# A change to a kernel

A Trainium2 kernel in raw Bass. Each change is traced through the code before it is run; then its result is given, and at the end why.

## The inputs

From the reference program:

~~~python
D_MODEL = 2048
BATCH = 1
SEQ = 256
DEPTH = 2
DEC_BATCH = 1
DEC_SEQ = 32
PAST_LEN = 256
CHUNK = 64
N_MIXERS = 2
N_LRU_LAYERS = (DEPTH + 1) // 2
N_POOL_LAYERS = DEPTH // 2
D_RNN = D_MODEL
LRU_HEADS = 8
LRU_BLOCK = D_RNN // LRU_HEADS
CONV_WIDTH = 4
LRU_C = 8.0
POOL_WINDOWS = (2, 4, 8, 16)
POOL_GROUPS = 4
POOL_GROUP_DIM = D_MODEL // POOL_GROUPS
POOL_STATE = max(POOL_WINDOWS) - 1
MOE_GROUPS = 4
MOE_EXPERTS_PER_GROUP = 4
N_EXPERTS = MOE_GROUPS * MOE_EXPERTS_PER_GROUP
MOE_TOP_K = 2
D_EXPERT = 512
DEEPNORM_ALPHA = (2.0 * DEPTH) ** 0.25
DEEPNORM_BETA = (8.0 * DEPTH) ** -0.25
LN_EPS = 1e-5
kernel_name = "hawk_pool_hmoe_stream_step"
F32 = jnp.float32
~~~

The reference program's inputs, by name, type and shape:

~~~text
x_prompt: float32 [1, 256, 2048]
x_sample: float32 [1, 32, 2048]
state_lru_h: float32 [1, 1, 2048]
state_lru_conv: float32 [1, 1, 3, 2048]
state_pool: float32 [1, 1, 15, 2048]
lru_w_in: float32 [1, 2048, 4096]
lru_conv_w: float32 [1, 4, 2048]
lru_conv_b: float32 [1, 2048]
lru_w_a: float32 [1, 8, 256, 256]
lru_b_a: float32 [1, 8, 256]
lru_w_x: float32 [1, 8, 256, 256]
lru_b_x: float32 [1, 8, 256]
lru_lambda: float32 [1, 2048]
lru_w_out: float32 [1, 2048, 2048]
pool_w: float32 [1, 4, 512, 512]
pool_scale: float32 [1, 2048]
ln_g: float32 [2, 2, 2048]
ln_b: float32 [2, 2, 2048]
moe_router_g_w: float32 [2, 2048, 4]
moe_router_g_b: float32 [2, 4]
moe_router_e_w: float32 [2, 2048, 16]
moe_router_e_b: float32 [2, 16]
moe_w_gate_up: float32 [2, 16, 2048, 1024]
moe_w_down: float32 [2, 16, 512, 2048]
~~~

## The kernel

This version passes the check below. Parts that the changes do not touch are left out, as marked.

~~~python
import numpy as np
import concourse.bass as bass
from concourse import mybir
from contextlib import ExitStack
F32 = mybir.dt.float32
F32R = mybir.dt.float32r
I32 = mybir.dt.int32
ALU = mybir.AluOpType
ACT = mybir.ActivationFunctionType
AX = mybir.AxisListType
D = 2048
KD = D // 128
TP, TS = 256, 32
T = TP + TS
TILES = [(0, 128), (128, 128), (256, 32)]
HEADS = 8
CW = 4
TG = TP + TS + CW - 1
SEAM = TP + CW - 2
UX = TG + CW - 1
NG, NE = 4, 4
FE = 512
KF = FE // 128
W = 96
ES = 64
MORE = (T - 1) // ES
FLAT = NG - 1
WINS = NG + MORE
OUTSIDE = float(1 << 20)
PW = 15
PT = TS + PW
ALPHA = 4.0 ** 0.25
EPS = 1e-5
NSLOT, SLOT = 6, 4096
# ... lines 35 to 42 left out
PARTS_CHUNK = SLOT // PART
PARTS_WIN = PER_WIN * PARTS_CHUNK
PARTS_OUT = N_OUT * PARTS_CHUNK
PARTS_HEAD = 2 * PARTS_CHUNK
PARTS_LRU = HEADS * PARTS_HEAD
XLO_SPLIT = 10
# ... lines 49 to 61 left out
NV = 2 + 2 * NE
# ... lines 63 to 65 left out
OUT_STEP = (16, 32)
V_CW, V_CB, V_BA, V_BX, V_LAM, V_LNG, V_LNB, V_SCALE, V_H0, V_CONV0 = 0, 4, 5, 6, 7, 8, 12, 16, 17, 18
def parts_base(l):
    return PARTS_LRU + PARTS_OUT + l * NG * PARTS_WIN
def slot_of(n):
    return (n + SLOT0) % NSLOT
def dmas_of(n):
    return 2 if n < C_OUT and n % 3 == 2 else 1
# ... lines 74 to 80 stand in the diff
    def start(self, i, per):
        self.i, self.per, self.n = i, per, 0
    def __call__(self, ins):
        self.n += 1
        ins.then_inc(self.sem, 1)
# ... lines 86 to 88 left out
def encoder_step(nc, A, O):
    ctx = ExitStack()
    with ctx:
        def sb(name, shape, dt=F32):
            return ctx.enter_context(nc.sbuf_tensor(name, shape, dt))
        def sem(name):
            return ctx.enter_context(nc.semaphore(name))
# ... lines 96 to 98 left out
        xT = sb("xT", [128, KD, T])
# ... lines 100 to 102 left out
        xtok = sb("xtok", [128, 3, D])
        arena = sb("arena", [128, 12 * TG])
        prmT = sb("prmT", [128, 24 * KD])
        wrT = sb("wrT", [128, 2, 20, KD])
        brow = sb("brow", [20, 2])
        lgT = sb("lgT", [20, T])
        ident = sb("ident", [128, 128])
        ones = sb("ones", [128, 128])
        place = sb("place", [128, T])
        share = sb("share", [128, 32])
        before = sb("before", [128, 128])
# ... lines 114 to 122 left out
        cst = sb("cst", [128, KD, 8])
        cstT = sb("cstT", [128, 128])
# ... lines 125 to 127 left out
        sp = [sb(f"sp{i}", [128, KD]) for i in range(4)]
        tiny = sb("tiny", [128, 1])
# ... lines 130 to 138 stand in the diff
        gate4 = sb("gate4", [128, 3, 4])
        les = sb("les", [128, 3, 4])
# ... lines 141 to 151 left out
        src_now = sb("src_now", [128, 1], I32)
        dst_now = sb("dst_now", [128, 2], I32)
        gslot = sb("gslot", [128, NE])
# ... lines 155 to 160 left out
        ps = ctx.enter_context(nc.psum_tensor("ps", [128, 8, 512], F32))
# ... lines 162 to 167 left out
        with nc.sbuf_tensor("work", [128, NPART * PART], F32) as work:
            pass
        whi = sb("whi", [128, NPART, PART], F32R)
        with nc.sbuf_tensor("xsel", [128, KD * NE * ES], F32) as xsel_f:
# ... lines 172 to 174 left out
        xsel = carve(xsel_f, 0, KD, NE * ES)
# ... lines 176 to 184 left out
        members = carve(work, 2788, 3, NG + NG * NE)
        rslot = carve(work, 2848, NE)
        last_block = carve(work, 3584, 512)
        Gh = members[:, :, 0:NG]
        th = carve(arena, 0, FE)
        P = carve(arena, FE, 3, WINS * W)
        XS, ZS = xtok[0:W, 0, :], xtok[0:W, 1, :]
# ... lines 192 to 197 stand in the diff
        prow_out = arena[0:PT, 0:D]
        UC, GG, GS, TR, TX, AA = [carve(arena, i * 2 * TG, 2, TG) for i in range(6)]
        TL = carve(sqm, 0, 2, TG)
        sq_last = [sqm[:, 0:T], sqm[:, T:2 * T], uext[:, 0, 0:T], uext[:, 1, 0:T]]
        sq_of = {0: [arena[:, i * T:(i + 1) * T] for i in range(KD - 4)] + sq_last, 2: sq_last * (KD // 4)}
# ... lines 203 to 208 left out
        prm_in, wr_in, pst_in, brow_in = sem("prm_in"), sem("wr_in"), sem("pst_in"), sem("brow_in")
# ... lines 210 to 219 left out
        tr_act = {i: sem(f"tr_act{i}") for i in (0, 1, 2)}
# ... lines 221 to 224 left out
        ri_read, decay_ready, q_ready, mult_ready = sem("ri_read"), sem("decay_ready"), sem("q_ready"), sem("mult")
# ... lines 226 to 228 left out
        z_ready = {i: sem(f"z_ready{i}") for i in (0, 2)}
        sq_ready = {i: sem(f"sq_ready{i}") for i in (0, 2)}
        sq_used = sem("sq_used")
        sums_copied = sem("sums_copied")
# ... lines 233 to 240 stand in the diff
        lg_done = [sem(f"lg_done{i}") for i in two]
# ... lines 242 to 252 left out
        x_out = [sem(f"x_out{i}") for i in two]
        P_ready = [sem(f"P_ready{i}") for i in two]
        gate_ready = [sem(f"gate_ready{i}") for i in two]
        slots_full = [sem(f"slots_full{i}") for i in two]
        src_ready = [sem(f"src_ready{i}") for i in two]
# ... lines 258 to 260 left out
        xsel_even = [sem(f"xsel_even{i}") for i in two]
        xsel_odd = [sem(f"xsel_odd{i}") for i in two]
        act_turned = [sem(f"act_turned{i}") for i in two]
        kept = [sem(f"kept{i}") for i in two]
# ... lines 265 to 270 left out
        rows_out = [sem(f"rows_out{i}") for i in two]
# ... lines 272 to 275 left out
        ln_row_in = sem("ln_row_in")
        back_in, back_turned, x_odd = sem("back_in"), sem("back_turned"), sem("x_odd")
        cst_done, cstT_full, cstT_ready = sem("cst_done"), sem("cstT_full"), sem("cstT_ready")
        pst_full, pst_copied = sem("pst_full"), sem("pst_copied")
# ... lines 280 to 439 left out
        def _(eng):
            for l in two:
                eng.dma_start(arena[l * KD:(l + 1) * KD, 0:512],
                              A["moe_router_g_w"][l].rearrange("(k p) g -> k (p g)", p=128)).then_inc(wr_in, 16)
                eng.dma_start(arena[l * KD:(l + 1) * KD, 512:2560],
                              A["moe_router_e_w"][l].rearrange("(k p) g -> k (p g)", p=128)).then_inc(wr_in, 16)
# ... lines 446 to 448 left out
            def rows(v, src):
                r0, q = (v % 8) * KD, v // 8
                eng.dma_start(prow[r0:r0 + src.shape[0], q, :], src).then_inc(prm_in, 16)
# ... lines 452 to 461 left out
            def evacuate_x(which, to_feature, part):
                for n in part:
                    if n % 2 and which == 0:
                        continue
                    i, q = n // 4, n % 4
                    t0, m = TILES[i]
                    eng.wait_ge(tr_full[which], n + 1)
# ... lines 469 to 478 stand in the diff
            evacuate_x(0, True, range(12))
            def high_part(p):
                n, at = ((p // PARTS_HEAD) * 3 + (p % PARTS_HEAD) // PARTS_CHUNK if p < PARTS_LRU else
                         C_OUT + (p - PARTS_LRU) // PARTS_CHUNK), p % PARTS_CHUNK
                if at == 0:
# ... lines 484 to 487 left out
            eng.wait_ge(tr_act[0], 6)
            eng.wait_ge(tr_dve[0], 6)
            for q in range(4):
                eng.activation(yhi[:, 4 * q:4 * q + 4, :], xT[:, 4 * q:4 * q + 4, :], ACT.Copy).then_inc(xs_hi, 1)
                high_part(q)
            for a in range(2):
                eng.wait_ge(init_tr, 1 + a)
                eng.activation(wrT[:, :, a * 10:a * 10 + 10, :].rearrange("p l j k -> p j l k"),
                               ps[:, 4 + a, 0:320].rearrange("p (j l k) -> p j l k", j=10, l=2), ACT.Copy).then_inc(init_cp, 1)
# ... lines 497 to 500 left out
            eng.activation(prmT[:, 0:336], ps[:, 7, 0:336], ACT.Copy).then_inc(init_cp, 1)
            def high_of_y(q):
                eng.activation(yhi[:, 4 * q:4 * q + 4, :], yT[:, 4 * q:4 * q + 4, :], ACT.Copy).then_inc(yhi_ready, 1)
            for h in range(HEADS):
# ... lines 505 to 530 left out
                for b in range(2):
# ... lines 532 to 534 left out
                    last = eng.activation(TX[:, b, :], ps[:, 6 + b, 0:TG], ACT.Tanh, scale=0.5,
                                          bias=half_bx[:, bass.ds(blk, 1)])
                last.then_inc(ri_read, 1)
                eng.wait_ge(ri_read, h + 2)
# ... lines 539 to 550 left out
            eng.wait_ge(head_done, HEADS + 1)
            high_of_y(3)
            def squares(n, blocks):
                for k in blocks:
                    eng.wait_ge(z_ready[n], k + 1)
# ... lines 556 to 558 left out
            for p in range(NPART, PARTS_OUT):
                high_part(PARTS_LRU + p)
# ... lines 561 to 598 stand in the diff
                    for j, o in enumerate(dst):
                        eng.dma_start(o.rearrange("(b p) -> b p", p=128), cstT[j:128:8, :]).then_inc(out_st, 16)
                else:
                    for i, name in enumerate(("ln_g", "ln_b")):
                        eng.dma_start(ln_row[i], A[name][1, 1:2, :].to_broadcast([W, D])).then_inc(ln_row_in, 16)
# ... lines 604 to 611 stand in the diff
                    last.then_inc(last_ready[l], 1)
                def spread(done):
                    eng.wait_ge(zvar_ready[l], done)
                    eng.activation(zr[0:W, :], zr[0:W, :], ACT.Sqrt).then_inc(zstd_ready[l], 1)
                def normalise(done, done_sem):
                    if l == 0:
                        eng.wait_ge(znorm_ready[l], done)
                        eng.activation(ZS, ZS, ACT.Identity, scale=zr[0:W, :], bias=zn[0:W, :]).then_inc(done_sem, 1)
                def window(w, first=False, own=False, ahead=False):
# ... lines 621 to 634 left out
                    eng.activation(spread_to[0:ES, :, :], ps[0:ES, 7, 0:NE * W].rearrange("p (e s) -> p e s", e=NE),
                                   ACT.Copy).then_inc(act_ready[l], 1)
                    for e in range(NE):
                        eng.wait_ge(parts_used, seq * PARTS_WIN + (parts0 + GU_END[e]))
                        eng.activation(th[0:ES, :], ps[0:ES, e % 2, :], ACT.Tanh, scale=0.5)
# ... lines 640 to 649 stand in the diff
                for q in range(0, PAIRS, 2):
                    even_rows(0, q)
                for w in range(FLAT):
                    window(w, first=w == 0, ahead=w < FLAT - 1)
# ... lines 654 to 661 left out
                if l == 0:
                    act_extra.append(eng.snap(n_win - NG))
                    eng.wait_ge(znorm_ready[0], n_win)
                    for q in range(2):
                        c = slice(q * 512, (q + 1) * 512)
                        eng.activation(ZS[:, c], ZS[:, c], ACT.Identity, scale=zr[0:W, :], bias=zn[0:W, :])\
                           .then_inc(rows_last[0], 1)
                    for k in range(0, KD, 2):
                        eng.wait_ge(back_turned, k + 1)
                        g, b = (V_LNG + 1) * KD + k, (V_LNB + 1) * KD + k
# ... lines 672 to 689 stand in the diff
        @block.tensor
        def _(eng):
            mm = nc.tensor.matmul
            eng.wait_ge(consts, 8)
            def transpose_x(which, to_feature, part=range(12)):
                for n in part:
                    i, q = n // 4, n % 4
                    t0, m = TILES[i]
                    if to_feature and q == 0:
                        eng.wait_ge(x_in[i], 16)
                    if n >= 4 and which == 0:
                        eng.wait_ge((tr_act if n % 2 == 0 else tr_dve)[which], (n - 4) // 2 + 1)
                    elif n >= 4:
                        eng.wait_ge(tr_act[which], n - 3)
                    for b in range(4):
                        k = 4 * q + b
                        if to_feature:
# ... lines 707 to 713 stand in the diff
            eng.wait_ge(tr_act[0], 6)
# ... lines 715 to 730 left out
            for h in range(HEADS):
                for j in range(2):
# ... lines 733 to 737 left out
                    for q in range(PARTS_CHUNK):
# ... lines 739 to 742 left out
                        for k in range(4 * q, 4 * q + 4):
                            for b in range(2):
                                at = (k % 4) * 256 + b * 128
# ... lines 746 to 756 left out
                eng.wait_ge(ri_read, h + 1)
                wv = ring_at(n)[:, 0:1024].rearrange("p (a k j) -> p a k j", a=2, k=2)
                for a in range(2):
                    for b in range(2):
                        for k in range(2):
# ... lines 762 to 767 stand in the diff
                    eng.wait_ge(ready, 4 * r + 4)
                    for j in range(4):
                        last = mm(ps[32 * j:32 * (j + 1), bank, 0:T], share[:, :], src[j], start=(r == 0),
                                  stop=(r == KD // 4 - 1), tile_position=(0, 32 * j))
                if r == KD // 4 - 1:
# ... lines 773 to 790 stand in the diff
                    for k in range(4 * q, 4 * q + 4):
# ... lines 792 to 798 stand in the diff
                    last.then_inc(parts_used, 1)
            def stay_awake(n):
# ... lines 801 to 833 stand in the diff
                    if q == 0:
                        eng.wait_ge(rows_in[l], w * 16 + 16)
                        eng.wait_ge(sel_ready[l], w * 2 + 1)
                    if q >= 2:
                        eng.wait_ge(xsel_odd[l] if q % 2 else xsel_even[l], w * (PAIRS // 2) + (q // 2))
# ... lines 839 to 845 left out
                eng.wait_ge(tr_act[1 + l], 12)
                if l == 0:
                    eng.wait_ge(cstT_ready, 1)
# ... lines 849 to 932 left out
                if l == 0:
# ... lines 934 to 944 left out
                    for k in range(KD):
                        if k >= 8:
                            eng.wait_ge(x_ready[1] if k % 2 == 0 else x_odd, k // 2 - 3)
# ... lines 948 to 954 left out
                        mm(ps[:, bank, TP:T], zk, place[:, TP:T], start=False, stop=True).then_inc(back_turned, 1)
# ... lines 956 to 960 left out
            eng.wait_ge(x_ready[1], KD // 2)
# ... lines 962 to 971 stand in the diff
                eng.wait_ge(ring_ready[slot_of(n)], pe_extra[0] * 64 + ready_at(n))
                wv = ring_at(n)[:, 0:2048].rearrange("p (k j) -> p k j", k=4)
                if g >= 1:
                    eng.wait_ge(z_ready[2], 4 * g)
# ... lines 976 to 986 left out
        def _(eng):
            V = nc.vector
            link = SelfOrder(eng, vself)
            TS_, TT_, STT = V.tensor_scalar, V.tensor_tensor, V.scalar_tensor_tensor
            def evacuate_x(which, to_feature, part=range(12)):
                for n in part:
# ... lines 993 to 995 left out
                    t0, m = TILES[i]
                    eng.wait_ge(tr_full[which], n + 1)
# ... lines 998 to 1003 left out
                    V.tensor_copy(o, s).then_inc(tr_dve[which], 1)
# ... lines 1005 to 1008 left out
                V.memset(mark[0:1, c:c + 1], 0.0).then_inc(s, n)
# ... lines 1010 to 1015 stand in the diff
            eng.wait_ge(consts, 8)
            link(V.tensor_copy(iota_f[:, :], iota_i[:, :]))
            link(V.tensor_copy(src_now[:, :], tok_i[:, 0:1]))
# ... lines 1019 to 1079 left out
            for h in range(HEADS):
# ... lines 1081 to 1112 left out
                STT(TL[:, :, :], GS[:, :, :], 1.0, TL[:, :, :], ALU.add, ALU.mult).then_inc(q_ready, 1)
# ... lines 1114 to 1128 left out
                STT(yT[:, bass.ds(h * 2, 2), 0:TP], GG[:, :, 0:TP], 0.5, TR[:, :, 0:TP], ALU.mult, ALU.mult)
                STT(yT[:, bass.ds(h * 2, 2), TP:T], GG[:, :, TP:T], 0.5, TR[:, :, TG - TS:TG], ALU.mult, ALU.mult)\
                    .then_inc(head_done, 1)
                lk.check()
            def out_add(i):
# ... lines 1134 to 1144 stand in the diff
                    out_add((part - NPART) // PARTS_CHUNK - 1)
                low_part(PARTS_LRU + part)
            for i in range((PARTS_OUT - 1 - NPART) // PARTS_CHUNK, N_OUT):
# ... lines 1148 to 1172 stand in the diff
                link(V.tensor_reduce(m[:, :, 0], v[:, :, :], AX.X, ALU.max))
                link(TT_(tmp[:, :, :], v[:, :, :], bc(m[:, :, :], 4), ALU.is_equal))
                fw = firstw[:, :].unsqueeze(1).to_broadcast([128, 3, 4])
                link(TT_(tmp[:, :, :], tmp[:, :, :], fw, ALU.mult))
# ... lines 1177 to 1186 stand in the diff
                link(TT_(r4[2][:, :, :], lg, bc(r1[0][:, :, :], 4), ALU.is_equal))
                fw = firstw[:, :].unsqueeze(1).to_broadcast([128, 3, 4])
# ... lines 1189 to 1192 left out
                for i in range(3):
                    o = lprod[:, i, :].rearrange("p (g j) -> p g j", g=4)
                    ins = TT_(o, logit[:, i, 4:20].rearrange("p (g j) -> p g j", g=4),
# ... lines 1196 to 1201 left out
                TT_(r1[2][:, :, :], r1[4][:, :, :], r1[0][:, :, :], ALU.subtract).then_inc(ex_in[l], 1)
                link(TT_(les[:, :, :], E1[:, :, :], gate4[:, :, :], ALU.add))
                for i in range(3):
                    ins = TT_(members[:, i, NG:].rearrange("p (g j) -> p g j", g=4),
                              Gh[:, i, :].unsqueeze(2).to_broadcast([128, 4, 4]),
                              les[:, i, :].unsqueeze(1).to_broadcast([128, 4, 4]), ALU.mult)
                ins.then_inc(oh_ready[l], 1)
                gw, rank, over_g = r4[2], r4[3], r4[4]
# ... lines 1210 to 1216 stand in the diff
                        Gh[:, i, :].unsqueeze(2).to_broadcast([128, 4, 4]), ALU.mult)
                link(TT_(gw[:, :, :], Gh, ahead[:, :, 0:NG], ALU.mult))
# ... lines 1219 to 1229 left out
                def overflow():
                    eng.wait_ge(cnt_done[l], 2)
                    block, first, slot = r1[1], r1[7], r1[0]
# ... lines 1233 to 1256 left out
                def one_hot(w0, w1):
                    for i in range(3):
                        iota = iota_f[:, 0:W] if w1 == 1 else slot_iota[:, w0 * W:w1 * W]
                        ins = TS_(P[:, i, w0 * W:w1 * W], iota, slotno[:, i, :], None, ALU.is_equal)
                    ins.then_inc(P_ready[l], 1)
# ... lines 1262 to 1276 left out
                def route(x):
                    link(TS_(t4[:, :], mbase[:, :], float(x), None, ALU.is_le))
                    link(TT_(t4[:, :], t4[:, :], gidx[:, :], ALU.mult))
                    link(STT(t4[:, :], more[:, :], float(x), t4[:, :], ALU.is_gt, ALU.mult))
                    link(V.tensor_reduce(route_f[:, 1 + x:2 + x], t4[:, :], AX.X, ALU.add))
# ... lines 1282 to 1288 stand in the diff
                    link(V.tensor_copy(slot_tok[0:W, :, :], placed[:, :, 0:2]))
                    V.tensor_copy(slot_src[0:W, 0:WINS], tk)
                    if l == 0:
                        link(TS_(f[0], held, -1.0, 1.0, ALU.mult, ALU.add))
# ... lines 1293 to 1302 left out
                def fetch_from(w):
                    V.tensor_copy(src_now[0:W, :], slot_src[0:W, bass.ds(w, 1)]).then_inc(src_ready[l], 1)
                def put_to(done):
                    for i in range(1 + l):
                        ins = V.tensor_copy(dst_now[0:W, i:i + 1], slot_dst[0:W, i, bass.ds(done - 1, 1)])
# ... lines 1308 to 1315 stand in the diff
                        rslot[0:W, :].unsqueeze(2).to_broadcast([W, NE, ES]), ALU.is_equal).then_inc(sel_ready[l], 1)
                def add_rows(b, done):
                    zb = ZS[:, b * 512:(b + 1) * 512]
# ... lines 1319 to 1321 left out
                def row_stats(done, b):
                    eng.wait_ge(z_done[l], done * 4 + (b + 1))
                    V.bn_stats(zstat[0:W, b, :], ZS[:, b * 512:(b + 1) * 512]).then_inc(vrow[l], 1)
                def row_var(done):
# ... lines 1326 to 1329 left out
                    TS_(zr[0:W, :], zmv[0:W, 1:2], EPS, None, ALU.add).then_inc(zvar_ready[l], 1)
                def row_scale(done):
                    eng.wait_ge(zstd_ready[l], done)
                    V.reciprocal(zr[0:W, :], zr[0:W, :]).then_inc(vscale[l], 1)
                    eng.wait_ge(vscale[l], done)
# ... lines 1335 to 1342 stand in the diff
                    c = slice(h * 1024, (h + 1) * 1024)
                    eng.wait_ge(vaff[l], done * 2 + (h + 1))
                    ins = STT(ZS[:, c], ZS[:, c], zr[0:W, :], ln_row[1][:, c], ALU.mult, ALU.add)
                    if h == 1:
                        ins.then_inc(done_sem, 1)
                def window(w, first=False, own=False, ahead=False):
                    seq = w if l == 0 else w + dve_extra[0]
                    lk = SelfOrder(eng, vmoe[l])
# ... lines 1351 to 1357 stand in the diff
                    if own:
# ... lines 1359 to 1363 left out
                    if first:
                        overflow()
                        if l == 0:
                            for a in range(WINS):
                                ins = TS_(slot_iota[:, a * W:(a + 1) * W], iota_f[:, 0:W], float(a * W), None, ALU.add)
                            link(ins)
                        one_hot(1, WINS)
                    else:
                        fetch_from(w + 1)
                        eng.wait_ge(kept[l], w + 1)
# ... lines 1374 to 1387 left out
                    for e in range(NE):
# ... lines 1389 to 1391 left out
                        if e == 0:
                            if first:
                                eng.wait_ge(slots_full[l], 3)
# ... lines 1395 to 1401 left out
                                signal(vgate[l], 1)
# ... lines 1403 to 1408 stand in the diff
                        for q in range(1, PAIRS, 2):
                            odd_rows(w + 1, q)
                    lk.check()
                one_hot(0, 1)
# ... lines 1413 to 1420 stand in the diff
                for w in range(FLAT):
                    window(w, first=w == 0, ahead=w < FLAT - 1)
                eng.wait_ge(route_ready[l], 1)
                n_win = eng.value_load(route_i[0:1, l, 0:1], min_val=NG, max_val=NG + MORE)
# ... lines 1425 to 1427 left out
                eng.wait_ge(kept[l], eng.snap(n_win + 1))
# ... lines 1429 to 1502 left out
_INS = ["x_prompt", "x_sample", "state_lru_h", "state_lru_conv", "state_pool", "lru_w_in", "lru_conv_w", "lru_conv_b",
# ... lines 1504 to 1513 left out
    A = {name: nc.dram_tensor(f"in_{name}", arrays[f"in_{name}"].shape, F32, kind="ExternalInput").ap() for name in _INS}
# ... lines 1515 to 1518 left out
~~~

## The check

Each version is built for the chip and then run in the instruction-level simulator with its race detector on. The run must end, and the outputs must be finite and agree with the reference within bounds. A version can fail by a data race, a semaphore race, a deadlock, NaN or inf, wrong values, a read of memory that it has not written, or a refusal by the build. The simulator fills memory that was never written with NaN and refuses most reads of bytes that still belong to an earlier tile. The race detector takes semaphore waits and drains, with what follows from them, as order. Queue order serves between TensorE's matmuls and transposes, except in the row-tile case below; on another engine it does not order a compute instruction's write after an earlier compute instruction's read, whatever the distance. It also counts as data races, when nothing orders them, two engines on one PSUM bank and 32-partition quadrant, reads included; two matmuls from different row tiles of one tiling mode into one bank and quadrant; and two Pool instructions in which different Q7 cores both read or both write the same 16 partitions, the cores being counted from each operand's start partition. A wait on an engine's compute instruction covers its earlier compute instructions. Most reads of SBUF or PSUM bytes last written under another tensor's name are refused, padding included.

## Change 1, to the kernel above

~~~diff
--- before.py
+++ after.py
@@ -74,7 +74,7 @@
 def ready_at(n):
     return 16 * sum(dmas_of(m) for m in range(n % NSLOT, n + 1, NSLOT))
 LRU_LINKS = 28
-MOE_LINKS = 6
+MOE_LINKS = 7
 class SelfOrder:
     def __init__(self, eng, sem):
         self.eng, self.sem, self.n, self.i, self.per = eng, sem, 0, None, 0
@@ -130,9 +130,13 @@
         mark = sb("mark", [1, 32])
         uext = sb("uext", [128, 2, UX])
         sqm = sb("sqm", [128, 2 * TG])
-        mean = sb("mean", [128, T])
-        rstd = sb("rstd", [128, T])
-        nmr = sb("nmr", [128, T])
+        mean = sb("mean", [128, 3 * 128])
+        msq = sb("msq", [128, 3 * 128])
+        tstat = sb("tstat", [128, 3, 3])
+        tvar, trstd, tnmr = [tstat[:, i, :] for i in range(3)]
+        shift_of = sb("shift_of", [128, 3, 20])
+        scol = sb("scol", [20, 2, 2])
+        srow = sb("srow", [128, 2, 2, 20])
         logit = sb("logit", [128, 3, 20])
         r4 = [sb(f"r4_{i}", [128, 3, 4]) for i in range(5)]
         E1 = sb("E1", [128, 3, 4])
@@ -192,6 +196,7 @@
         prow = carve(sqm, 0, 3, 128)
         xTf = xT[:, :, :].rearrange("p k t -> p (k t)")
         ln_row = [xTf[0:W, i * D:(i + 1) * D] for i in range(2)]
+        res_row = [ln_row, [arena[0:W, FE:FE + D], xtok[0:W, 2, :]]]
         wg_row = arena[0:2 * KD, 0:512].rearrange("k (p g) -> k p g", g=4)
         we_row = arena[0:2 * KD, 512:2560].rearrange("k (p g) -> k p g", g=16)
         pstrow = arena[0:120, 2560:2816].rearrange("r (a p) -> r a p", a=2)
@@ -233,8 +238,8 @@
         stat_done = {i: sem(f"stat_done{i}") for i in (0, 2)}
         var_ready = {i: sem(f"var_ready{i}") for i in (0, 2)}
         std_ready = {i: sem(f"std_ready{i}") for i in (0, 2)}
-        norm_q = {i: sem(f"norm_q{i}") for i in (0, 2)}
-        x_ready = {i: sem(f"x_ready{i}") for i in (0, 1, 2)}
+        router_sums, router_ready, cols_ready = sem("router_sums"), sem("router_ready"), sem("cols_ready")
+        x_ready = {1: sem("x_ready1")}
         two = range(2)
         lgT_done = [sem(f"lgT_done{i}") for i in two]
         lgT_ready = [sem(f"lgT_ready{i}") for i in two]
@@ -469,10 +474,10 @@
                     if to_feature:
                         o = xT[:, 4 * q:4 * q + 4, t0:t0 + m]
                         s = ps[:, 4 + n % 4, :].rearrange("p (k c) -> p k c", k=4)[:, :, 0:m]
+                        eng.activation(o, s, ACT.Copy).then_inc(tr_act[which], 1)
                     else:
-                        o = xtok[0:m, i, q * 512:(q + 1) * 512]
-                        s = ps[0:m, 4 + n % 4, :]
-                    eng.activation(o, s, ACT.Copy).then_inc(tr_act[which], 1)
+                        eng.activation(xtok[0:m, i, q * 512:(q + 1) * 512], ps[0:m, n % 4, :], ACT.Identity,
+                                       scale=trstd[0:m, i:i + 1], bias=tnmr[0:m, i:i + 1]).then_inc(tr_act[which], 1)
             for l in two:
                 eng.dma_start(brow[0:4, l:l + 1], A["moe_router_g_b"][l].rearrange("(j o) -> j o", o=1)).then_inc(brow_in, 16)
                 eng.dma_start(brow[4:20, l:l + 1], A["moe_router_e_b"][l].rearrange("(j o) -> j o", o=1)).then_inc(brow_in, 16)
@@ -561,38 +566,33 @@
                 c = p // PARTS_CHUNK - 2
                 if p % PARTS_CHUNK == 1 and c >= 0:
                     squares(0, range(2 * c, 2 * c + 2))
-            def layer_norm(n, vec):
+            def layer_norm(n):
                 squares(n, range(12, KD))
                 eng.wait_ge(stat_done[n], 1)
-                eng.activation(nmr[:, :], ps[:, 6, 0:T], ACT.Copy).then_inc(sums_copied, 1)
+                eng.activation(msq[:, 0:T], ps[:, 6, 0:T], ACT.Copy).then_inc(sums_copied, 1)
                 eng.wait_ge(var_ready[n], 1)
-                eng.activation(rstd[:, :], rstd[:, :], ACT.Sqrt).then_inc(std_ready[n], 1)
-                for k in range(KD):
-                    if k % 4 == 0:
-                        eng.wait_ge(norm_q[n], k // 4 + 1)
-                    g, b = (V_LNG + vec) * KD + k, (V_LNB + vec) * KD + k
-                    eng.activation(xT[:, k, :], z[:, k, :], ACT.Identity, scale=prmT[:, g:g + 1],
-                                   bias=prmT[:, b:b + 1]).then_inc(x_ready[n], 1)
+                eng.activation(trstd, tvar, ACT.Sqrt).then_inc(std_ready[n], 1)
             def moe(l):
-                if l == 0:
-                    eng.wait_ge(brow_in, 64)
-                eng.wait_ge(lgT_done[l], 1)
-                eng.activation(lgT[:, :], ps[0:20, 1, 0:T], ACT.Identity, bias=brow[:, l:l + 1]).then_inc(lgT_ready[l], 1)
+                eng.wait_ge(cols_ready, l + 1)
                 def rows(i):
                     t0, m = TILES[i]
                     evacuate_x(1 + l, False, range(4 * i, 4 * i + 4))
                     eng.wait_ge(tr_act[1 + l], 4 * i + 4)
                     eng.dma_start(x_rows[l][t0:t0 + m, :], xtok[0:m, i, :]).then_inc(x_out[l], 16)
                 rows(0)
+                rows(1)
+                rows(2)
+                for dst, name in zip(res_row[l][l:], ("ln_g", "ln_b")[l:]):
+                    if l == 1:
+                        eng.wait_ge(x_out[l], 48)
+                    eng.dma_start(dst, A[name][l, 0:1, :].to_broadcast([W, D])).then_inc(ln_row_in, 16)
                 eng.wait_ge(ex_in[l], 1)
                 eng.activation(r4[1][:, :, :], r4[0][:, :, :], ACT.Exp).then_inc(ex_out[l], 1)
-                rows(1)
-                rows(2)
                 eng.wait_ge(ex_in[l], 2)
                 eng.activation(r1[3][:, :, :], r1[2][:, :, :], ACT.Exp).then_inc(ex_out[l], 1)
                 if l == 0:
                     eng.wait_ge(cstT_full, 1)
-                    eng.activation(cstT[:, :], ps[:, 2, 0:128], ACT.Copy).then_inc(cstT_ready, 1)
+                    eng.activation(cstT[:, :], ps[:, 6, 128:256], ACT.Copy).then_inc(cstT_ready, 1)
                     eng.wait_ge(cstT_ready, 1)
                     dst = [O["lru_conv_prompt"][0, 0, k] for k in range(3)] + [O["lru_conv_sample"][0, 0, k] for k in range(3)]
                     dst += [O["lru_h_prompt"][0, 0], O["lru_h_sample"][0, 0]]
@@ -604,8 +604,12 @@
                 base = C_MOE0 if l == 0 else C_MOE1
                 def even_rows(w, q):
                     eng.wait_ge(rows_turned[l], w * PAIRS + (q + 1))
-                    eng.activation(xsel[:, 2 * q:2 * q + 2, :], ps[:, 6, :].rearrange("p (k c) -> p k c", k=2), ACT.Copy)\
-                       .then_inc(xsel_even[l], 1)
+                    for b in range(2):
+                        k = 2 * q + b
+                        g, c = (V_LNG + 2 * l) * KD + k, (V_LNB + 2 * l) * KD + k
+                        last = eng.activation(xsel[:, k, :], ps[:, 6, b * 256:(b + 1) * 256], ACT.Identity,
+                                              scale=prmT[:, g:g + 1], bias=prmT[:, c:c + 1])
+                    last.then_inc(xsel_even[l], 1)
                 def take_last():
                     for r, c in enumerate(LAST_OF_BANK):
                         last = eng.activation(last_block[c * QB:(c + 1) * QB, :], ps[3 * QB:4 * QB, 2 + r, :], ACT.Copy)
@@ -640,10 +644,9 @@
                         eng.activation(up[0:ES, :], ps[ES:2 * ES, e % 2, :], ACT.Copy).then_inc(th_ready[l], 1)
                         eng.wait_ge(act_turned[l], w * (NE + 1) + (e + 2))
                         eng.activation(act[:, e % 2, :], ps[:, 6 + e % 2, 0:KF * W], ACT.Copy).then_inc(act_ready[l], 1)
-                        if e == 1:
-                            if not first:
-                                eng.wait_ge(rows_out[l], w * OUT_STEP[l])
-                            eng.activation(ZS, XS, ACT.Copy, scale=ALPHA).then_inc(kept[l], 1)
+                        if e == 0 and first and l == 1:
+                            eng.wait_ge(slots_full[l], 3)
+                            eng.dma_start(res_row[1][0], A["ln_g"][1, 0:1, :].to_broadcast([W, D])).then_inc(ln_row_in, 16)
                     if ahead:
                         for q in range(0, PAIRS, 2):
                             even_rows(w + 1, q)
@@ -672,18 +675,18 @@
                         eng.activation(xT[:, k, :], ps[:, BACK_BANK[k % 8], 0:T], ACT.Identity, scale=prmT[:, g:g + 1],
                                        bias=prmT[:, b:b + 1]).then_inc(x_ready[1], 1)
             act_extra = []
-            layer_norm(0, 0)
+            layer_norm(0)
             moe(0)
             for q in range(4):
                 eng.wait_ge(pst_full, q + 1)
-                eng.activation(prow_out[:, q * 512:(q + 1) * 512], ps[0:PT, 4 + q % 2, :], ACT.Copy)\
+                eng.activation(prow_out[:, q * 512:(q + 1) * 512], ps[0:PT, 4, :], ACT.Copy)\
                    .then_inc(pst_copied, 1)
                 if q >= 1:
                     squares(2, range(4 * q - 4, 4 * q))
             eng.wait_ge(pst_copied, 4)
             eng.dma_start(O["pool_prompt"][0, 0], prow_out[0:PW, :]).then_inc(out_st, 16)
             eng.dma_start(O["pool_sample"][0, 0], prow_out[TS:PT, :]).then_inc(out_st, 16)
-            layer_norm(2, 2)
+            layer_norm(2)
             eng.wait_ge(out_st, 160)
             moe(1)
             eng.wait_ge(out_st, 160)
@@ -707,7 +710,7 @@
                             last = nc.tensor.transpose(ps[:, 4 + n % 4, b * 128:b * 128 + m],
                                                        xtok[0:m, i, k * 128:(k + 1) * 128], ident[0:m, 0:m])
                         else:
-                            last = nc.tensor.transpose(ps[0:m, 4 + n % 4, b * 128:(b + 1) * 128],
+                            last = nc.tensor.transpose(ps[0:m, n % 4, b * 128:(b + 1) * 128],
                                                        xT[:, k, t0:t0 + m], ident[:, :])
                     last.then_inc(tr_full[which], 1)
             transpose_x(0, True)
@@ -762,6 +765,14 @@
                             last = mm(ps[:, 4 + 2 * a + b, 0:TG], wv[:, a, k, b * 128:(b + 1) * 128], UC[:, k, :],
                                       start=(k == 0), stop=(k == 1))
                 last.then_inc(chunks_done, 1)
+            def router_rows():
+                eng.wait_ge(ri_read, HEADS + 1)
+                for l in two:
+                    for k in range(KD):
+                        g = (V_LNG + 2 * l) * KD + k
+                        last = mm(ps[0:20, 5, 2 * l:2 * l + 2], wrT[:, l, :, k], prmT[:, g:g + 4 * KD + 1:4 * KD],
+                                  start=(k == 0), stop=(k == KD - 1))
+                last.then_inc(router_sums, 1)
             def sum_blocks(n, r):
                 for bank, ready, src in ((7, z_ready[n], [z[:, 4 * r + j, :] for j in range(4)]),
                                          (6, sq_ready[n], sq_of[n][4 * r:4 * r + 4])):
@@ -773,18 +784,37 @@
                     last.then_inc(stat_done[n], 1)
                 elif n == 2:
                     last.then_inc(sq_used, 1)
+                if n == 0:
+                    eng.wait_ge(router_ready, 2)
+                for k in range(4 * r, 4 * r + 4):
+                    last = mm(ps[0:20, 5, 0:T], wrT[:, n // 2, :, k], z[:, k, :], start=(k == 0), stop=(k == KD - 1))
+                if r == KD // 4 - 1:
+                    last.then_inc(lgT_done[n // 2], 1)
             def total(n):
+                transpose_x(1 + n // 2, False, range(4))
                 eng.wait_ge(sums_copied, n + 2)
-                mm(ps[:, 7, 0:T], ones[:, :], mean[:, :], start=True, stop=True)
-                mm(ps[:, 6, 0:T], ones[:, :], nmr[:, :], start=True, stop=True).then_inc(stat_done[n], 1)
+                for a, partial in enumerate((mean, msq)):
+                    for i in range(3):
+                        last = mm(ps[:, 7, 3 * a + i:3 * a + i + 1], partial[:, i * 128:(i + 1) * 128], ones[:, 0:1],
+                                  start=True, stop=True)
+                last.then_inc(stat_done[n], 1)
             for i in range(N_OUT):
                 n = C_OUT + i
-                if i >= 3:
-                    eng.wait_ge(z_ready[0], 2 * (i - 2))
+                if i >= 2:
+                    eng.wait_ge(z_ready[0], 2 * (i - 1))
+                if i == 1:
+                    eng.wait_ge(router_ready, 1)
+                    for l in two:
+                        for a in range(2):
+                            last = mm(ps[:, 5, 32 + (2 * l + a) * 20:32 + (2 * l + a + 1) * 20],
+                                      scol[:, l, a:a + 1].to_broadcast([20, 128]), ident[0:20, 0:20], start=True, stop=True)
+                    last.then_inc(router_sums, 1)
                 if i in (5, 7):
                     sum_blocks(0, (i - 5) // 2)
                 for q in range(PARTS_CHUNK):
                     part = PARTS_LRU + i * PARTS_CHUNK + q
+                    if i == 0 and q == 3:
+                        router_rows()
                     if i == 0:
                         eng.wait_ge(ylo_ready, q + 1)
                     eng.wait_ge(lo_ready, part + 1)
@@ -792,7 +822,7 @@
                         for b in range(2):
                             at = (k % 4) * 256 + b * 128
                             hi, lo = whi[:, part % NPART, at:at + 128], lo_at(n, q)[:, at:at + 128]
-                            o = ps[:, (2 * i + b) % 6, 0:T]
+                            o = ps[:, (2 * i + b) % 4, 0:T]
                             mm(o, hi, yhi[:, k, :], start=(k == 0), stop=False)
                             mm(o, hi, ylo[:, k, :], start=False, stop=False)
                             last = mm(o, lo, yhi[:, k, :], start=False, stop=(k == KD - 1))
@@ -801,33 +831,27 @@
                 for _ in range(n):
                     mm(ps[:, 2, 0:T], ones[:, :], prmT[:, 0:T], start=True, stop=True)
             def moe(l):
-                stay_awake(12)
-                for k in range(KD):
-                    eng.wait_ge(x_ready[2 * l], k + 1)
-                    last = mm(ps[0:20, 1, 0:T], wrT[:, l, :, k], xT[:, k, :], start=(k == 0), stop=(k == KD - 1))
-                last.then_inc(lgT_done[l], 1)
                 eng.wait_ge(lgT_ready[l], 1)
                 for i, (t0, m) in enumerate(TILES):
-                    last = nc.tensor.transpose(ps[0:m, 0, i * 32:i * 32 + 20], lgT[:, t0:t0 + m], ident[0:20, 0:20])
+                    last = nc.tensor.transpose(ps[0:m, 6, i * 32:i * 32 + 20], lgT[:, t0:t0 + m], ident[0:20, 0:20])
                 last.then_inc(lg_done[l], 1)
-                transpose_x(1 + l, False, range(8))
+                transpose_x(1 + l, False, range(4, 12))
                 eng.wait_ge(oh_ready[l], 1)
                 m = NG + NG * NE
                 for i in range(3):
                     for j in range(i + 1):
-                        last = mm(ps[:, 1, i * m:(i + 1) * m], (before if j == i else ones)[:, :], members[:, j, :],
+                        last = mm(ps[:, 4, i * m:(i + 1) * m], (before if j == i else ones)[:, :], members[:, j, :],
                                   start=(j == 0), stop=(j == i))
                 last.then_inc(cnt_done[l], 1)
-                transpose_x(1 + l, False, range(8, 12))
                 if l == 0:
                     eng.wait_ge(cst_done, 1)
-                    nc.tensor.transpose(ps[:, 2, 0:128], cst[:, :, :].rearrange("p b j -> p (b j)"), ident[:, :])\
+                    nc.tensor.transpose(ps[:, 6, 128:256], cst[:, :, :].rearrange("p b j -> p (b j)"), ident[:, :])\
                         .then_inc(cstT_full, 1)
                 base = C_MOE0 if l == 0 else C_MOE1
                 def slots(at, wins, m, c0):
                     for w in wins:
                         for i in range(3):
-                            last = mm(ps[0:W, 3, at + w * m:at + (w + 1) * m], P[:, i, w * W:(w + 1) * W],
+                            last = mm(ps[0:W, 5, at + w * m:at + (w + 1) * m], P[:, i, w * W:(w + 1) * W],
                                       vals[:, i, c0:c0 + m], start=(i == 0), stop=(i == 2))
                     last.then_inc(slots_full[l], 1)
                 def select_rows(w, q):
@@ -962,10 +986,10 @@
             eng.wait_ge(x_odd, KD // 2)
             for g in range(NG):
                 n = C_POOL + g
-                if g >= 2:
-                    eng.wait_ge(pst_copied, g - 1)
+                if g >= 1:
+                    eng.wait_ge(pst_copied, g)
                 for b in range(4):
-                    last = nc.tensor.transpose(ps[0:PT, 4 + g % 2, b * 128:(b + 1) * 128], xT[:, 4 * g + b, T - PT:T],
+                    last = nc.tensor.transpose(ps[0:PT, 4, b * 128:(b + 1) * 128], xT[:, 4 * g + b, T - PT:T],
                                                ident[:, :])
                 last.then_inc(pst_full, 1)
                 eng.wait_ge(pool_diff, g + 1)
@@ -1010,6 +1034,8 @@
             V.memset(tiny[:, :], 1e-30)
             V.memset(uext[:, :, :], 0.0)
             V.memset(place[:, :], 0.0)
+            V.memset(mean[:, :], 0.0)
+            V.memset(msq[:, :], 0.0)
             V.memset(valid[:, 0:2, :], 1.0)
             link(V.memset(valid[:, 2, :], 0.0))
             link(V.memset(valid[0:32, 2, :], 1.0))
@@ -1134,11 +1160,21 @@
                 eng.wait_ge(parts_used, NPART + PARTS_LRU + (i + 1) * PARTS_CHUNK)
                 for b in range(2):
                     k = 2 * i + b
-                    STT(z[:, k, :], xT[:, k, :], ALPHA, ps[:, k % 6, 0:T], ALU.mult, ALU.add).then_inc(z_ready[0], 1)
+                    STT(z[:, k, :], xT[:, k, :], ALPHA, ps[:, k % 4, 0:T], ALU.mult, ALU.add).then_inc(z_ready[0], 1)
             low_of_y(2)
             eng.wait_ge(head_done, HEADS + 1)
             low_of_y(3)
+            eng.wait_ge(brow_in, 64)
+            eng.wait_ge(router_sums, 1)
+            sums = ps[0:20, 5, 0:4].rearrange("p (l a) -> p l a", l=2)
+            V.tensor_copy(scol[:, :, 0], sums[:, :, 0])
+            TT_(scol[:, :, 1], sums[:, :, 1], brow[:, :], ALU.add).then_inc(router_ready, 1)
             keep_state(HEADS - 1)
+            for l in two:
+                gain = prmT[:, (V_LNG + 2 * l) * KD:(V_LNG + 2 * l + 1) * KD]
+                ins = TT_(wrT[:, l, :, :], wrT[:, l, :, :], gain.unsqueeze(1).to_broadcast([128, 20, KD]), ALU.mult)
+            eng.wait_ge(router_sums, 2)
+            V.tensor_copy(srow[:, :, :, :], ps[:, 5, 32:112].rearrange("p (l a j) -> p l a j", l=2, a=2)).then_inc(router_ready, 1)
             signal(cst_done, 1)
             for part in range(NPART, PARTS_OUT):
                 if part >= PARTS_CHUNK + NPART and (part - NPART) % PARTS_CHUNK == 0:
@@ -1148,25 +1184,31 @@
                 out_add(i)
             eng.wait_ge(z_ready[0], KD)
             eng.wait_ge(parts_used, NPART + PARTS_LRU + PARTS_OUT)
-            def ln_stats(n):
+            def layer_norm(n):
+                l = n // 2
                 eng.wait_ge(stat_done[n], 1)
-                V.tensor_copy(mean[:, :], ps[:, 7, 0:T]).then_inc(sums_copied, 1)
+                V.tensor_copy(mean[:, 0:T], ps[:, 7, 0:T]).then_inc(sums_copied, 1)
+                link(V.memset(logit[:, :, :], 0.0))
+                eng.wait_ge(lgT_done[l], 1)
+                V.tensor_copy(lgT[:, :], ps[0:20, 5, 0:T]).then_inc(lgT_ready[l], 1)
                 eng.wait_ge(stat_done[n], 2)
-                link(V.tensor_copy(mean[:, :], ps[:, 7, 0:T]))
-                link(TT_(nmr[:, :], mean[:, :], mean[:, :], ALU.mult))
-                link(STT(nmr[:, :], ps[:, 6, 0:T], EPS, nmr[:, :], ALU.add, ALU.subtract))
-                TS_(rstd[:, :], nmr[:, :], EPS * 0.5, None, ALU.max).then_inc(var_ready[n], 1)
+                tmean, tmsq = ps[:, 7, 0:3], ps[:, 7, 3:6]
+                link(V.tensor_copy(tnmr, tmean))
+                link(TT_(tvar, tnmr, tnmr, ALU.mult))
+                link(STT(tvar, tmsq, EPS, tvar, ALU.add, ALU.subtract))
+                TS_(tvar, tvar, EPS * 0.5, None, ALU.max).then_inc(var_ready[n], 1)
                 eng.wait_ge(std_ready[n], 1)
-                link(V.reciprocal(rstd[:, :], rstd[:, :]))
-                link(STT(nmr[:, :], mean[:, :], -1.0, rstd[:, :], ALU.mult, ALU.mult))
-            def ln_quarter(n, q):
-                zq = z[:, 4 * q:4 * q + 4, :]
-                link(TT_(zq, zq, rstd[:, :].unsqueeze(1).to_broadcast([128, 4, T]), ALU.mult))
-                TT_(zq, zq, nmr[:, :].unsqueeze(1).to_broadcast([128, 4, T]), ALU.add).then_inc(norm_q[n], 1)
-            def layer_norm(n):
-                ln_stats(n)
-                for q in range(4):
-                    ln_quarter(n, q)
+                link(V.reciprocal(trstd, trstd))
+                STT(tnmr, tnmr, -1.0, trstd, ALU.mult, ALU.mult).then_inc(cols_ready, 1)
+                eng.wait_ge(cols_ready, l + 1)
+                for i in range(3):
+                    ins = STT(shift_of[:, i, :], srow[:, l, 0, :], tnmr[:, i:i + 1], srow[:, l, 1, :], ALU.mult, ALU.add)
+                link(ins)
+                eng.wait_ge(lg_done[l], 1)
+                for i, (t0, m) in enumerate(TILES):
+                    ins = STT(logit[0:m, i, :], ps[0:m, 6, i * 32:i * 32 + 20], trstd[0:m, i:i + 1], shift_of[0:m, i, :],
+                              ALU.mult, ALU.add)
+                link(ins)
             def bc(v, n):
                 return v.to_broadcast([128, 3, n])
             def first_max(out, v, m, tmp, tmp1):
@@ -1177,10 +1219,6 @@
                 link(V.tensor_reduce(tmp1[:, :, 0], tmp[:, :, :], AX.X, ALU.max))
                 link(TT_(out[:, :, :], tmp[:, :, :], bc(tmp1[:, :, :], 4), ALU.is_equal))
             def moe(l):
-                link(V.memset(logit[:, :, :], 0.0))
-                eng.wait_ge(lg_done[l], 1)
-                V.tensor_copy(logit[:, 0:2, :], ps[:, 0, 0:64].rearrange("p (i j) -> p i j", i=2)[:, :, 0:20])
-                link(V.tensor_copy(logit[0:32, 2, :], ps[0:32, 0, 64:84]))
                 lg = logit[:, :, 0:4]
                 link(V.tensor_reduce(r1[0][:, :, 0], lg, AX.X, ALU.max))
                 TT_(r4[0][:, :, :], lg, bc(r1[0][:, :, :], 4), ALU.subtract).then_inc(ex_in[l], 1)
@@ -1210,7 +1248,7 @@
                 link(TT_(gw[:, :, :], Gh, gidx[:, :].unsqueeze(1).to_broadcast([128, 3, 4]), ALU.mult))
                 link(V.tensor_reduce(slotno[:, :, 0], gw[:, :, :], AX.X, ALU.add))
                 eng.wait_ge(cnt_done[l], 1)
-                ahead = ps[:, 1, 0:3 * (NG + NG * NE)].rearrange("p (i m) -> p i m", i=3)
+                ahead = ps[:, 4, 0:3 * (NG + NG * NE)].rearrange("p (i m) -> p i m", i=3)
                 pos, most, over, fit = r1[0], r1[1], r1[4], r1[8]
                 for i in range(3):
                     TT_(lprod[:, i, :].rearrange("p (g j) -> p g j", g=4), ahead[:, i, NG:].rearrange("p (g j) -> p g j", g=4),
@@ -1282,7 +1320,7 @@
                     if x == MORE - 1:
                         V.tensor_copy(route_i[0:1, l, :], route_f[0:1, :]).then_inc(route_ready[l], 1)
                 base = C_MOE0 if l == 0 else C_MOE1
-                placed = ps[0:W, 3, 64:64 + NV * WINS].rearrange("p (w m) -> p w m", m=NV)
+                placed = ps[0:W, 5, 64:64 + NV * WINS].rearrange("p (w m) -> p w m", m=NV)
                 def places():
                     tk, held = slot_tok[0:W, :, 0], slot_tok[0:W, :, 1]
                     f = [slot_f[0:W, i, :] for i in range(2)]
@@ -1308,8 +1346,12 @@
                     ins.then_inc(dst_ready[l], 1)
                 def odd_rows(w, q):
                     eng.wait_ge(rows_turned[l], w * PAIRS + (q + 1))
-                    V.tensor_copy(xsel[:, 2 * q:2 * q + 2, :], ps[:, 7, :].rearrange("p (k c) -> p k c", k=2))\
-                     .then_inc(xsel_odd[l], 1)
+                    for b in range(2):
+                        k = 2 * q + b
+                        g, c = (V_LNG + 2 * l) * KD + k, (V_LNB + 2 * l) * KD + k
+                        ins = TS_(xsel[:, k, :], ps[:, 7, b * 256:(b + 1) * 256], prmT[:, g:g + 1], prmT[:, c:c + 1],
+                                  ALU.mult, ALU.add)
+                    ins.then_inc(xsel_odd[l], 1)
                 def choose(lk, ranks):
                     lk(TS_(rslot[0:W, :], ranks, -1.0, None, ALU.add))
                     TT_(sel[0:W, :, :], iota_f[0:W, 0:ES].unsqueeze(1).to_broadcast([W, NE, ES]),
@@ -1335,8 +1377,6 @@
                     if l == 0:
                         STT(zn[0:W, :], zmv[0:W, 0:1], -1.0, zr[0:W, :], ALU.mult, ALU.mult).then_inc(znorm_ready[l], 1)
                 def row_affine(h):
-                    if h == 0:
-                        eng.wait_ge(ln_row_in, 32)
                     c = slice(h * 1024, (h + 1) * 1024)
                     STT(ZS[:, c], ZS[:, c], zmv[0:W, 0:1], ln_row[0][:, c], ALU.subtract, ALU.mult).then_inc(vaff[l], 1)
                 def row_finish(done, h, done_sem):
@@ -1351,7 +1391,7 @@
                     lk.start(w, MOE_LINKS)
                     if first:
                         eng.wait_ge(slots_full[l], 2)
-                        lk(TS_(gslot[0:W, :], ps[0:W, 3, 16:16 + NE], 0.5, None, ALU.mult))
+                        lk(TS_(gslot[0:W, :], ps[0:W, 5, 16:16 + NE], 0.5, None, ALU.mult))
                     else:
                         eng.wait_ge(vgate[l], 1)
                         lk(V.tensor_copy(gslot[0:W, :], slot_gate[0:W, bass.ds(w * NE, NE)]))
@@ -1403,6 +1443,13 @@
                                 more_windows()
                                 for x in range(MORE):
                                     route(x)
+                        if e == 1:
+                            eng.wait_ge(ln_row_in, 32 + 64 * l)
+                            if not first:
+                                eng.wait_ge(rows_out[l], w * OUT_STEP[l])
+                            lk(STT(ZS, XS, ALPHA, res_row[l][0], ALU.mult, ALU.mult))
+                            STT(ZS, res_row[l][1], ALPHA, ZS, ALU.mult, ALU.add).then_inc(kept[l], 1)
+                        if e == 0:
                             eng.wait_ge(act_turned[l], w * (NE + 1) + 1)
                             choose(lk, slot_rank[0:W, bass.ds((w + 1) * NE, NE)])
                     if ahead:
@@ -1413,8 +1460,8 @@
                 link(TT_(over_g[:, :, :], Gh, bc(over[:, :, :], 4), ALU.mult))
                 signal(oh_ready[l], 1)
                 eng.wait_ge(slots_full[l], 1)
-                V.tensor_copy(src_now[0:W, :], ps[0:W, 3, 0:1]).then_inc(src_ready[l], 1)
-                choose(link, ps[0:W, 3, 2:2 + NE])
+                V.tensor_copy(src_now[0:W, :], ps[0:W, 5, 0:1]).then_inc(src_ready[l], 1)
+                choose(link, ps[0:W, 5, 2:2 + NE])
                 gates()
                 for q in range(1, PAIRS, 2):
                     odd_rows(0, q)
~~~

### Trace

1. Hunks in diff order.
 - `MOE_LINKS` goes 6 to 7.
 - `mean` becomes [128,384]; `msq`, `tstat`, `shift_of`, `scol`, `srow` are new; `rstd`, `nmr` go.
 - `res_row` names `ln_row` (in `xT`) for l=0, and `arena[0:W, FE:FE+D]` with `xtok[0:W,2,:]` for l=1.
 - Semaphores: `norm_q`, `x_ready[0]`, `x_ready[2]` go; `router_sums`, `router_ready`, `cols_ready` come.
 - ScalarE: token-row evacuation from banks 0-3 applies scale and bias; `layer_norm` shrinks; `moe` loads gain and bias rows; `cstT` reads bank 6; `even_rows` applies the affine; `kept` leaves; pool state reads bank 4 only.
 - TensorE: transposes to banks 0-3, `router_rows`, router logits in bank 5, column statistics in bank 7, out-projection in four banks, logit transposes in bank 6, counts in bank 4, slots in bank 5.
 - VectorE: padding memsets, router setup, `layer_norm`, `odd_rows`, `kept`, the moved `ln_row_in` wait.

2. Links. A window gains one `lk(`, on the first `STT(ZS, XS, ALPHA, ...)`; the second STT increments `kept`. `choose(lk, ...)` still runs once, under the new `if e == 0:`. The count 7 agrees with `lk.check()`.

3. Router setup. Is `wrT` ready at `router_rows()`? It waits `ri_read` 9, a ScalarE increment later than the copies into `wrT` and `prmT[:, 0:336]`. The largest column read is (12+2)*16+15 = 239, and `g:g+65:64` gives gain and bias. Bank 5 was last read by ScalarE before that increment.
 VectorE waits `brow_in` 64 and `router_sums` 1, fills `scol`, raises `router_ready` to 1. At i=1 TensorE waits for that, writes columns 32-111 of bank 5, raises `router_sums` to 2. VectorE scales `wrT` only after `router_sums` 1, and copies `srow` after 2. The `router_ready` 2 increment covers the earlier scaling, and `sum_blocks(0, 0)` waits for it.
 `router_rows` stands before the q=3 `ylo_ready` wait. VectorE waits for `router_sums` 2 before low parts from NPART on; chunk 0 needs parts 0-3. `last_block` ends at 3584+512 = 4096 words of `work`, and a part is 1024 wide, so NPART is at least 4. No cycle closes.

4. Out-projection banks. i=2 uses 0 and 1 again and waits `z_ready` 2; i=3 waits 4 and reuses 2, 3; i=7 waits 12. `out_add` reads `k % 4`, the same banks. VectorE's `out_add(j)` waits only for chunk j, so TensorE's wait for chunk i-2 closes. Banks 5, 6 and 7 hold separate accumulation groups; the Trainium skill's PSUM page says a first matmul clears bits over its own bank only, so the interleaved groups do not disturb each other.

5. Statistics. `sums_copied` reaches n+2 before bank 7 is overwritten, so both partial copies are complete. Columns 0-5 are single matmuls. Are the padding columns 288-383 written? `V.memset(mean[:, :], 0.0)` and the `msq` one cover them; the result there is variance EPS and a finite reciprocal. The in-place chain on `tvar` and `tnmr` is linked, or passes through `std_ready` and `cols_ready`. Each statistics op has only one PSUM tensor.

6. What do the token transposes read? They read `xT[:, k, t0:t0+m]`, yet nothing now copies `z` to `xT`. The removed ScalarE activation did so. If `z` is another buffer, layer 0 would transpose the raw input. The definition of `z` is left out. Printed sizes bear on it: the ring is 6*4096*4 = 98304 bytes, `xtok` 24576, `arena` 13968, and each [128,16,288] tensor 18432, so `z` must share storage with something. `z` written in place from `xT` fits `STT(z, xT, ALPHA, ps)`. The edited transpose statement changed its bank and kept `xT`. This is not proved; it remains the chief doubt, and no printed line makes it a fault.

7. Transpose order. By `total`, `sum_blocks` r=3 has waited `z_ready` 16, so VectorE has read banks 0-3. n=4 in `moe` waits `tr_act` 1, n=11 waits 8. ScalarE evacuates after `cols_ready` l+1. This order closes.

8. Banks in `moe`. Logit transposes enter bank 6 after `sums_copied`; VectorE reads them before `oh_ready`, for which TensorE waits before `cstT`. `cstT_ready` precedes row selection. Counts in bank 4 for l=1 follow pool state: ScalarE's `sums_copied` increment follows its last `pst_copied`. The bank 5 slots follow VectorE's `lgT` copy, signalled by `lgT_ready`. `take_last` reads `2 + r`; four 96-row blocks fill three banks of four quadrants, so 2-4 are the likely output banks; the output lines are left out.

9. Pool state in one bank. g=1 waits `pst_copied` 1, g=3 waits 3. ScalarE copies q before `squares(2, ...)`, and TensorE transposes g before waiting for `z_ready[2]`. No cycle.

10. Affine rows. l=0: two DMAs into `xT` after `tr_act[1]` 12; VectorE waits 32. l=1: `ln_b` brings 48 after `x_out` 48, the two `ln_row` loads 80, `arena` 96; VectorE waits 32+64 = 96. This wait precedes the row finish that lost its own. The `arena` target lies over P, 3*8*96 = 2304 words from FE; `slots_full` 3 ends P's reads. ScalarE waits for that after e=0, and VectorE also waits for it in e=0, so e=1 work on ScalarE is not a visible prerequisite.

11. `kept` on VectorE. Does `eng.wait_ge(kept[l], w + 1)` before the e loop wait on VectorE's own later increment? The end waits `n_win + 1` for n_win windows, so the count starts one ahead: w=1 needs 2, the initial one and window 0. It closes. The previous ScalarE copy at e=1 also followed a product of VectorE e=1, which agrees.
 XS is ordered by `rows_turned`, behind TensorE's `rows_in` wait. Reuse of ZS waits `rows_out` w*OUT_STEP. The row finish for w-1 must precede e=1 on VectorE; those lines are left out, though the space before the e loop suits it.

12. Values. `x_rows` holds the normalised row without gain; `even_rows` and `odd_rows` apply gain and bias per feature partition, and ZS applies them per column. Empty selected columns become the bias, finite, and are not placed. Logits are rstd*(w g z) plus -mean*rstd*S0 + S1, with the router bias once in S1. For the logits this is the same function.

13. Space: the printed tensors exchange 3456 bytes for about 3700, a small growth.

14. Forecast: no certain fault was found. The riskiest new access is the transpose of `xT` in `total`, ordered by `z_ready` 16 but depending on `z` living in `xT`. Next is `kept`, closed by the `n_win + 1` count. A pass is expected.

Verdict before the run: it passes the check (chance of passing: 70 in 100).

### Result

The version passed the check.

## Why change 1 passed

A near version failed with a data race:

~~~text
PsumBankConflict: PSUM bank conflict (core 0): Activation READ(ps) and the earlier PE WRITE(ps) both use PSUM bank 5, partitions 0-31, and nothing orders them: the earlier instruction is PE instruction #1684 and engine Activation is only synchronized with PE instructions through #1673.
Prior Instruction I-4335 :  PE Matmult out=[dt.float32@ps_set+2560:[[4096, 20], [1, 2]]] in=[dt.float32@prmT_set+138:[[384, 128], [64, 2]], dt.float32@wrT_set+10:[[640, 128], [16, 20]]] start_tensor_calc=False stop_tensor_calc=False tile_size=(128, 32) tile_position=(0, 0) 
[cut]
~~~

From that version to this one:

~~~diff
--- before.py
+++ after.py
@@ -766,10 +766,12 @@
                                       start=(k == 0), stop=(k == 1))
                 last.then_inc(chunks_done, 1)
-            for l in two:
-                for k in range(KD):
-                    g = (V_LNG + 2 * l) * KD + k
-                    last = mm(ps[0:20, 5, 2 * l:2 * l + 2], wrT[:, l, :, k], prmT[:, g:g + 4 * KD + 1:4 * KD],
-                              start=(k == 0), stop=(k == KD - 1))
-            last.then_inc(router_sums, 1)
+            def router_rows():
+                eng.wait_ge(ri_read, HEADS + 1)
+                for l in two:
+                    for k in range(KD):
+                        g = (V_LNG + 2 * l) * KD + k
+                        last = mm(ps[0:20, 5, 2 * l:2 * l + 2], wrT[:, l, :, k], prmT[:, g:g + 4 * KD + 1:4 * KD],
+                                  start=(k == 0), stop=(k == KD - 1))
+                last.then_inc(router_sums, 1)
             def sum_blocks(n, r):
                 for bank, ready, src in ((7, z_ready[n], [z[:, 4 * r + j, :] for j in range(4)]),
@@ -812,4 +814,6 @@
                 for q in range(PARTS_CHUNK):
                     part = PARTS_LRU + i * PARTS_CHUNK + q
+                    if i == 0 and q == 3:
+                        router_rows()
                     if i == 0:
                         eng.wait_ge(ylo_ready, q + 1)
~~~

The place that broke in the near version is PSUM bank 5. The gate products of a head write `ps[:, 4 + 2 * a + b, 0:TG]`, so `a=0, b=1` fills bank 5 for ScalarE to read; that tanh line is left out. `router_rows` then reuses `ps[0:20, 5, ...]`. One wait that keeps it right is `eng.wait_ge(ri_read, HEADS + 1)`. The count runs one ahead: TensorE waits `h + 1` before head h's gate products and ScalarE waits `h + 2` after its own increment, so 9 means ScalarE has finished head 7's gates.

The near version issued these matmuls straight after the heads with no such wait. Its message pairs an Activation read with a PE write on bank 5, partitions 0-31. The named matmul reads `prmT_set+138`, that is 8*16+10: l=0, k=10, the eleventh router matmul. #1684 minus 11 is #1673, so ScalarE was likely synchronized only through the last gate matmul. The reader is likely the gate tanh; the message does not name it.

The call now stands at `i == 0 and q == 3`, after three parts of the first chunk. The wait alone at the old place is not run.

The rule is the message's and the Trainium skill's PSUM page's: two engines may not touch one bank and quadrant unordered, reads included.

On a chip. No chip run of this version is shown, and a pass in the simulator leaves that open.

The trace in hindsight. The forecast was right. Step 3 decided it: it took `ri_read` 9 as the end of ScalarE's reads of bank 5, which is what the near version lacked. It gave that one sentence and rested on the left-out gate read. 

Step 6 was a guess that `z` lies in `xT`; the sizes listed do not prove it. The pass settles that `xT` holds the sums when the rows are transposed. Step 8's output banks 2-4, step 3's early low parts and step 11's initial `kept` increment and place of the row finish rested on left-out lines; the run found no fault there. The closing ranking named `xT` and then `kept`, and left out bank 5, the place that had failed.

To carry over. When new matmuls reuse a PSUM bank that another engine was reading in the preceding loop, look for a TensorE wait on that engine's last read, and count the semaphore through the final trip, including any initial increment.
